# A change to a kernel

A Trainium2 kernel in raw Bass. Each change is traced through the code before it is run; then its result is given, and at the end why.

## The inputs

From the reference program:

~~~python
D_MODEL = 1024
BATCH = 1
SEQ = 256
DEPTH = 1
HEAD_DIM = 64
DSWA_PATTERNS = ((128, 1), (512, 4), (2048, 16))
DSWA_HEADS_PER_GROUP = 4
DSWA_GROUPS = len(DSWA_PATTERNS)
DSWA_HEADS = DSWA_GROUPS * DSWA_HEADS_PER_GROUP
FOX_HEADS = 8
ATTN_BLOCK = 128
NUM_BUCKETS = 32
MAX_DISTANCE = 2048
N_EXPERTS = 32
TOP_K = 4
D_FF_EXPERT = D_MODEL
SWIGLU_LIMIT = 7.0
SWIGLU_ALPHA = 1.702
EXPERT_BLOCK = 256
RMS_EPS = 1e-6
NEG_INF = -1e30
DSWA_WIDTH = DSWA_HEADS * HEAD_DIM
DSWA_OUT_WIDTH = DSWA_HEADS_PER_GROUP * HEAD_DIM
FOX_WIDTH = FOX_HEADS * HEAD_DIM
IN_PROJ_WIDTH = 3 * DSWA_WIDTH + 3 * FOX_WIDTH + FOX_HEADS + 2 * D_MODEL
kernel_name = "hybrid_dilated_fox_moe_layer"
_drawn_inputs = setup_inputs
def setup_inputs(seed: int = 0) -> dict:
    key = jax.random.key(seed)
    ks = jax.random.split(key, 20)
    f32 = jnp.float32
    nrm = lambda k, shape, s: jax.random.normal(k, shape, f32) * s
    return {
        "x": nrm(ks[0], (BATCH, SEQ, D_MODEL), 1.0),
        "ln1_g": 1.0 + nrm(ks[1], (DEPTH, D_MODEL), 0.02),
        "w_in": nrm(ks[2], (DEPTH, D_MODEL, IN_PROJ_WIDTH), D_MODEL ** -0.5),
        "b_forget": jnp.linspace(1.0, 6.0, FOX_HEADS, dtype=f32)[None, :] + nrm(ks[3], (DEPTH, FOX_HEADS), 0.1),
        "b_gate": nrm(ks[4], (DEPTH, 2 * D_MODEL), 0.1),
        "q_norm_a": 1.0 + nrm(ks[5], (DEPTH, HEAD_DIM), 0.02),
        "k_norm_a": 1.0 + nrm(ks[6], (DEPTH, HEAD_DIM), 0.02),
        "q_norm_b": 1.0 + nrm(ks[7], (DEPTH, HEAD_DIM), 0.02),
        "k_norm_b": 1.0 + nrm(ks[8], (DEPTH, HEAD_DIM), 0.02),
        "rel_bias": nrm(ks[9], (NUM_BUCKETS, DSWA_HEADS), 0.5),
        "w_branch_a": nrm(ks[10], (DEPTH, DSWA_OUT_WIDTH, D_MODEL), DSWA_OUT_WIDTH ** -0.5),
        "w_branch_b": nrm(ks[11], (DEPTH, FOX_WIDTH, D_MODEL), FOX_WIDTH ** -0.5),
        "w_out": nrm(ks[12], (DEPTH, D_MODEL, D_MODEL), D_MODEL ** -0.5),
        "ln2_g": 1.0 + nrm(ks[13], (DEPTH, D_MODEL), 0.02),
        "w_router": nrm(ks[14], (DEPTH, D_MODEL, N_EXPERTS), D_MODEL ** -0.5),
        "b_router": nrm(ks[15], (DEPTH, N_EXPERTS), 0.01),
        "w_gate_up": nrm(ks[16], (DEPTH, N_EXPERTS, D_MODEL, 2 * D_FF_EXPERT), D_MODEL ** -0.5),
        "b_gate_up": nrm(ks[17], (DEPTH, N_EXPERTS, 2 * D_FF_EXPERT), 0.01),
        "w_down": nrm(ks[18], (DEPTH, N_EXPERTS, D_FF_EXPERT, D_MODEL), D_FF_EXPERT ** -0.5),
        "b_down": nrm(ks[19], (DEPTH, N_EXPERTS, D_MODEL), 0.01),
    }
def setup_inputs(seed=0):
    import zlib
    import numpy as np
    out = dict(_drawn_inputs(seed))
    spreads = {}
    factors = {'ln1_g': 2.784,
     'b_gate': 2.881,
     'q_norm_a': 6.904,
     'k_norm_a': 4.896,
     'q_norm_b': 7.674,
     'k_norm_b': 3.592,
     'b_gate_up': 23.79,
     'b_down': 27.471,
     'ln2_g': 2.683,
     'b_router': 4.064}
    for name, (base, spread) in spreads.items():
        noise = np.random.default_rng([zlib.crc32(name.encode()), seed]).standard_normal(out[name].shape)
        drawn = base * np.exp(spread * noise) if base else spread * noise
        out[name] = __import__('jax').numpy.asarray(drawn.astype(out[name].dtype))
    for name, factor in factors.items():
        out[name] = (out[name] * factor).astype(out[name].dtype)
    return out
~~~

## The kernel

This version passes the check below. Parts that the changes do not touch are left out, as marked.

~~~python
from contextlib import ExitStack
import numpy as np
import concourse.bass as bass
from concourse import mybir
F32 = mybir.dt.float32
I32 = mybir.dt.int32
U32 = mybir.dt.uint32
ALU = mybir.AluOpType
ACT = mybir.ActivationFunctionType
AX_X = mybir.AxisListType.X
P = 128
D = 1024
SEQ = 256
TT = SEQ // P
KB = D // P
HD = 64
GROUPS, SLOTHEADS = 3, 4
AH = GROUPS * SLOTHEADS
AW = AH * HD
FH = 8
FW = FH * HD
EPS = 1e-6
NEG = -1e30
NB = 32
NE = 32
TOPK = 4
LIMIT, ALPHA = 7.0, 1.702
SLOTS = 64
MAXPASS = SEQ // SLOTS
BIG = 10000.0
RING = 6
SLOT = 4096
BANK = 512
QKW = 2 * AW + 2 * FW
VW = AW + FW
IN_CHUNKS = [
# ... lines 37 to 49 left out
NQK = 6
NIN = len(IN_CHUNKS)
NSMALL = 12
GATE0 = 8
QK_BATCHES = [(0, 4, 0), (4, 2, 0), (6, 4, 1), (10, 2, 1), (12, 4, 2), (16, 4, 3)]
FLIP_AT = 2
TOEP = 2 * P + P
PAIRS = ([("a", t, s) for t in range(TT) for s in (0, 2)]
         + [("b", t, s) for t in range(TT) for s in (0, 2, 4, 6)])
NPAIR = len(PAIRS)
NPA = 2 * TT
NU = 2 * NPAIR
NUA = 2 * NPA
def keys(p):
    return (PAIRS[p][1] + 1) * P
def width(p):
    return keys(p) * (GROUPS if PAIRS[p][0] == "a" else 1)
def blocks(p):
    kind, t, _ = PAIRS[p]
    return [(i, g, k) for i in range(2) for g in range(GROUPS if kind == "a" else 1) for k in range(t + 1)]
PIECES = [(p, blocks(p)[n:n + 4]) for p in range(NPAIR) for n in range(0, len(blocks(p)), 4)]
NGATE = TT * (NIN - GATE0)
def attention_order():
    order, filled = [], 0
    def fill(count):
        nonlocal filled
        for _ in range(min(count, NGATE * KB - filled)):
            order.append(("fill", filled))
            filled += 1
# ... lines 79 to 86 left out
        for i, (v, _) in enumerate(PIECES):
# ... lines 88 to 95 left out
ATTENTION = attention_order()
def build(nc, a, out):
    with ExitStack() as ctx:
        def sb(name, shape, dt=F32):
            return ctx.enter_context(nc.sbuf_tensor(name, shape, dt))
        def sem(name):
            return ctx.enter_context(nc.semaphore(name))
        ring = [sb(f"ring{i}", [P, SLOT]) for i in range(RING)]
        ps = [ctx.enter_context(nc.psum_tensor(f"ps{i}", [P, 2 * BANK], F32)) for i in range(4)]
        def bank(i):
            return ps[i // 2][:, (i % 2) * BANK:(i % 2 + 1) * BANK]
        xres = sb("xres", [P, TT, D])
        reg_n = sb("reg_n", [P, TT * D])
        reg_t = sb("reg_t", [P, KB * SEQ])
        reg_a = sb("reg_a", [P, TT * QKW])
        reg_b = sb("reg_b", [P, TT * QKW])
        vals = sb("vals", [P, TT, VW])
        gates = sb("gates", [P, TT, 2 * D])
        reg_r = sb("reg_r", [P, AH * SEQ])
        h = reg_n[:, :].rearrange("p (t d) -> p t d", t=TT)
        gate_bias = reg_n[:, :]
        merged = h
        xflat = xres[:, :, :].rearrange("p t d -> p (t d)")
# ... lines 119 to 121 left out
        hT = reg_t[:, :].rearrange("p (k s) -> p k s", k=KB)
        oT = reg_t[:, 0:6 * SEQ].rearrange("p (k s) -> p k s", k=6)
        qk = reg_a[:, :].rearrange("p (t d) -> p t d", t=TT)
        sq = reg_b[:, 2048:2048 + TT * BANK].rearrange("p (t d) -> p t d", t=TT)
        qkT = reg_b[:, :].rearrange("p (k s) -> p k s", k=QKW // P)
        mT = reg_b[:, 0:KB * SEQ].rearrange("p (k s) -> p k s", k=KB)
        bgu = reg_b[:, 2048:4096]
        bdown = reg_b[:, 4096:5120]
        toep = reg_r[:, :].rearrange("p (h c) -> p h c", h=AH)
        prod = reg_r[:, 0:2048].rearrange("p (i b c) -> p i b c", i=2, b=2)
        onehot = reg_b[0:NB, 0:TOEP]
        rmask = reg_b[0:AH, TOEP:2 * TOEP]
        rrow = reg_b[0:AH, 2 * TOEP:3 * TOEP]
        rel = reg_b[0:NB, 3 * TOEP:3 * TOEP + AH]
        vflat = vals[:, :, :].rearrange("p t d -> p (t d)")
# ... lines 137 to 139 left out
        GT = vflat[0:NE, 2 * hw:2 * hw + SEQ]
        logits, mask, G, posm = (vflat[:, 3 * hw + i * TT * NE:3 * hw + (i + 1) * TT * NE]
                                 .rearrange("p (t e) -> p t e", t=TT) for i in range(4))
        at = [0]
        def take(n):
            at[0] += n
            assert at[0] <= TT * QKW
            return reg_a[:, at[0] - n:at[0]]
        probs = [take(2 * GROUPS * SEQ).rearrange("p (i c) -> p i c", i=2) for _ in range(2)]
        probsT = [take(BANK) for _ in range(4)]
        at[0] = 0
        xT = take(KB * SLOTS).rearrange("p (k s) -> p k s", k=KB)
        glu_g, glu_u, glu_s, mid = [take(2 * P) for _ in range(4)]
        midT = take(4 * P).rearrange("p (j b s) -> p j b s", j=2, b=2)
        yb = take(BANK)
        pick = take(TT * SLOTS).rearrange("p (t s) -> p t s", t=TT)
        gpick = take(TT * P).rearrange("p (t s) -> p t s", t=TT)
        gpickT = take(TT * P)
        sel_e = take(SLOTS)
        cols = take(5)
        take(3)
        table = take(5 * (MAXPASS * NE + 1)).rearrange("p (e c) -> p e c", c=5)
        zeros = h[:, 0, 0:SEQ]
        ident = sb("ident", [P, P])
        anti = sb("anti", [P, P])
        ones = sb("ones", [P, P])
# ... lines 166 to 169 left out
        slot_no = sb("slot_no", [P, P])
# ... lines 171 to 198 left out
        cmax = sb("cmax", [P, 1])
        over = sb("over", [P, MAXPASS - 1])
        more = sb("more", [P, 1])
        counts = sb("counts", [P, 2], I32)
        scratch = nc.dram_tensor("rel_rows", [AH * TOEP], F32, kind="Internal")
        landed = [sem(f"landed{i}") for i in range(RING)]
        used = sem("used")
        x_in, g1_in, rel_op_in, small_in = sem("x_in"), sem("g1_in"), sem("rel_op_in"), sem("small_in")
        gbias_in, ebias_in, x2_in = sem("gbias_in"), sem("ebias_in"), sem("x2_in")
# ... lines 208 to 220 left out
        oT_ps, oT_act, oT_dve, br_ps, br_mul, merged_ok = (sem(n) for n in (
            "oT_ps", "oT_act", "oT_dve", "br_ps", "br_mul", "merged_ok"))
        mT_ps, mT_ok, wo_ps, x1_ok = (sem(n) for n in ("mT_ps", "mT_ok", "wo_ps", "x1_ok"))
# ... lines 224 to 226 left out
            "lg_ps", "lg_ok", "tops", "topm", "gexp2", "rt", "mask_ok"))
        pos_ps, GT_ps, GT_ok, tab_ok, cnt_ok = (sem(n) for n in ("pos_ps", "GT_ps", "GT_ok", "tab_ok", "cnt_ok"))
        zero_ok = sem("zero_ok")
        col_ok, pick_ok, xg_ps, xg_ok, gp_ps, gp_ok = (sem(n) for n in (
            "col_ok", "pick_ok", "xg_ps", "xg_ok", "gp_ps", "gp_ok"))
        gu_ps, g_ok, sig_ok, u_ok, ug_ok, mid_ok, midT_ps, midT_ok = (sem(n) for n in (
            "gu_ps", "g_ok", "sig_ok", "u_ok", "ug_ok", "mid_ok", "midT_ps", "midT_ok"))
        dn_ps, yb_ok, scat = sem("dn_ps"), sem("yb_ok"), sem("scat")
        fin, stored = sem("fin"), sem("stored")
        n_pre = NIN + 4
        lands = [[16 * (i // RING + 1)] for i in range(n_pre)]
        extra = {NIN % RING: NIN}
        def landing(n):
            s = n % RING
            return 16 * (n // RING + 1) + (16 if s in extra and n >= extra[s] else 0)
        pre_land = [max([landing(n) for n in range(n_pre) if n % RING == s]) for s in range(RING)]
        PER = 6
        def eslot(c):
            return (n_pre + c) % RING
        w_in = a["w_in"][0]
        def expert_load(eng, e, c):
            slot = ring[eslot(c)]
            if c < 4:
                j, kh = c // 2, c % 2
                src = a["w_gate_up"][0][bass.ds(e, 1)].rearrange(
                    "o (p k) (w j c) -> p (o k) w j c", k=KB, w=2, j=2)[:, kh * 4:kh * 4 + 4, :, j, :]
                dst = slot[:, :].rearrange("p (k w c) -> p k w c", k=4, w=2)
                for w in range(2):
                    eng.dma_start(dst[:, :, w, :], src[:, :, w, :]).then_inc(landed[eslot(c)], 16)
            else:
                kh = c - 4
                src = a["w_down"][0][bass.ds(e, 1)].rearrange("o (k p) c -> p (o k) c", p=P)[:, kh * 4:kh * 4 + 4, :]
                eng.dma_start(slot[:, :].rearrange("p (k c) -> p k c", k=4), src).then_inc(landed[eslot(c)], 16)
        def eland(c):
            return 32 if c < 4 else 16
        block = ctx.enter_context(nc.Block())
        @block.sync
        def _(sp):
            for t in range(TT):
                sp.dma_start(xres[:, t, :], a["x"][0, t * P:(t + 1) * P, :]).then_inc(x_in, 16)
            for n, (c0, w, _) in enumerate(IN_CHUNKS):
                if n >= RING:
                    sp.wait_ge(proj, 2 * (n - RING + 1))
                sp.dma_start(ring[n % RING][:, 0:KB * w].rearrange("p (k c) -> p k c", k=KB),
                             w_in.rearrange("(p k) c -> p k c", k=KB)[:, :, c0:c0 + w]).then_inc(landed[n % RING], 16)
            def in_chunk_read(n):
                if n < GATE0:
                    sp.wait_ge(proj, 2 * (n + 1))
                else:
                    sp.wait_ge(gate_ps, TT * (n - GATE0 + 1))
            wbr = [(NIN, 0, a["w_branch_a"][0], 0, 2), (NIN, 2, a["w_branch_b"][0], 0, 2),
                   (NIN + 1, 0, a["w_branch_b"][0], 2, 2), (NIN + 2, 0, a["w_out"][0], 0, 4),
                   (NIN + 3, 0, a["w_out"][0], 4, 4)]
            for n, k0, w, b0, nb in wbr:
                in_chunk_read(n - RING)
                sp.dma_start(ring[n % RING][:, k0 * D:(k0 + nb) * D].rearrange("p (k c) -> p k c", k=nb),
                             w.rearrange("(k p) c -> p k c", p=P)[:, b0:b0 + nb, :]).then_inc(landed[n % RING], 16)
            for c in range(PER):
                if c < 2:
                    in_chunk_read(NIN - 2 + c)
                elif c < 4:
                    sp.wait_ge(br_ps, 2 * TT)
                else:
                    sp.wait_ge(wo_ps, 2 * TT)
                if c == 2:
                    sp.wait_ge(oT_ps, 2)
                    for t in range(TT):
                        sp.dma_start(xres[:, t, :], a["x"][0, t * P:(t + 1) * P, :]).then_inc(x2_in, 16)
                expert_load(sp, 0, c)
            def refill(t, e):
                for c in range(PER):
                    if c in (0, 2, 4):
                        sp.wait_ge(used, t * 3 + (c // 2 - 2))
                    elif c < 4:
                        sp.wait_ge(gu_ps, t * 2 + (c // 2 - 1))
                    else:
                        sp.wait_ge(dn_ps, t)
                    expert_load(sp, e, c)
            with sp.Fori(1, NE) as e:
                refill(e, e)
            sp.wait_ge(cnt_ok, 3)
            passes = sp.value_load(counts[0:1, 1:2], min_val=1, max_val=MAXPASS)
            with sp.If(passes > 1):
                with sp.Fori(1, passes) as q:
                    with sp.Fori(0, NE) as e:
                        refill(q * NE + e, e)
            for t in range(TT):
                sp.wait_ge(fin, t + 1)
                sp.dma_start(out[0, t * P:(t + 1) * P, :], xres[:, t, :]).then_inc(stored, 16)
            sp.wait_ge(stored, 16 * TT)
        @block.gpsimd
        def _(pool):
            pool.memset(ones[:, :], 1.0).then_inc(consts, 1)
            pool.memset(zeros, 0.0).then_inc(consts, 1)
            pool.wait_ge(consts, 2)
            pool.affine_select(out=ident[:, :], in_=zeros[:, 0:P], compare_op=ALU.not_equal, fill=1.0, base=0,
                               pattern=[[-1, P]], channel_multiplier=1).then_inc(consts, 1)
            pool.affine_select(out=tri_le[:, :], in_=ones[:, :], compare_op=ALU.is_ge, fill=0.0, base=0,
                               pattern=[[1, P]], channel_multiplier=-1).then_inc(consts, 1)
            pool.affine_select(out=tri_lt[:, :], in_=ones[:, :], compare_op=ALU.is_gt, fill=0.0, base=0,
                               pattern=[[1, P]], channel_multiplier=-1).then_inc(consts, 1)
            pool.affine_select(out=causal[:, :], in_=zeros, compare_op=ALU.is_ge, fill=NEG, base=P,
                               pattern=[[-1, SEQ]], channel_multiplier=1).then_inc(consts, 1)
            pool.iota(iota_i[:, :], pattern=[[0, 2], [1, SLOTS]], base=0, channel_multiplier=0).then_inc(consts, 1)
            pool.iota(exp_i[:, :], pattern=[[1, NE]], base=0, channel_multiplier=0).then_inc(consts, 1)
            pool.iota(thr_i[:, :], pattern=[[SLOTS, MAXPASS - 1]], base=SLOTS, channel_multiplier=0).then_inc(consts, 1)
            pool.wait_ge(consts, 9)
            pool.tensor_copy(slot_no[:, :], iota_i[:, :]).then_inc(consts, 1)
            pool.tensor_copy(exp_no[:, :], exp_i[:, :]).then_inc(consts, 1)
            pool.tensor_copy(thr[:, :], thr_i[:, :]).then_inc(consts, 1)
            pool.affine_select(out=anti[:, :], in_=zeros[:, 0:P], compare_op=ALU.not_equal, fill=1.0, base=1 - P,
                               pattern=[[1, P]], channel_multiplier=1).then_inc(consts, 1)
            for c in range(NQK):
                s0, w, _, d0 = [x for x in IN_CHUNKS[c][2] if x[2] == "qk"][0]
                for t in range(TT):
                    pool.wait_ge((ev_act, ev_dve)[t], c + 1)
                    if c:
                        pool.wait_ge(qsum, TT * c)
                    q = qk[:, t, d0:d0 + w]
                    pool.tensor_tensor(sq[:, t, 0:w], q, q, ALU.mult).then_inc(qsq, 1)
            pool.wait_ge(gbias_in, 16)
            for i in range(NGATE):
                pool.wait_ge(gate_raw, i + 1)
                o = (i // TT) * BANK
                g = gates[:, i % TT, o:o + BANK]
                pool.tensor_tensor(g, g, gate_bias[:, o:o + BANK], ALU.add).then_inc(gate_z, 1)
            pool.wait_ge(tab_ok, 1)
            pool.wait_ge(cnt_ok, 3)
            steps = pool.value_load(counts[0:1, 0:1], min_val=NE, max_val=MAXPASS * NE)
            def select(t, first):
                pool.tensor_copy(cols, table[:, bass.ds(t, 1), :].rearrange("p o c -> p (o c)")).then_inc(col_ok, 1)
                pool.wait_ge(col_ok, t + 1)
                if not first:
                    pool.wait_ge(xg_ps, t)
                    pool.wait_ge(gp_ps, t)
                    pool.wait_ge(gu_ps, 2 * t)
                pool.tensor_tensor(sel_e, ones[:, 0:SLOTS], cols[:, 4:5].to_broadcast([P, SLOTS]), ALU.mult)
                for tt in range(TT):
                    pool.tensor_scalar(pick[:, tt, :], slot_no[:, 0:SLOTS], cols[:, tt:tt + 1], None, ALU.is_equal)
                for tt in range(TT):
                    last = pool.tensor_scalar(gpick[:, tt, :], slot_no[:, :], cols[:, tt:tt + 1],
                                              cols[:, 2 + tt:3 + tt], ALU.is_equal, ALU.mult)
                last.then_inc(pick_ok, 1)
            select(0, True)
            with pool.Fori(0, steps) as t:
                pool.wait_ge(pick_ok, t + 1)
                select(t + 1, False)
        @block.scalar
        def _(act):
            act.dma_start(g1[:, :], a["ln1_g"][0].rearrange("(p k) -> p k", k=KB)).then_inc(g1_in, 16)
            for dst, src in ((rel, a["rel_bias"]), (onehot, a["bucket_onehot"]), (rmask, a["reach_mask"])):
                act.dma_start(dst, src).then_inc(rel_op_in, 16)
            small = [
                (fbias[:, :], a["b_forget"][0:1, :].to_broadcast([P, FH])),
# ... lines 381 to 460 left out
                               accum_out=esum[:, t:t + 1]).then_inc(gexp2, 1)
            act.wait_ge(GT_ps, 1)
            act.activation(GT, bank(5)[0:NE, 0:SEQ], ACT.Copy).then_inc(GT_ok, 1)
            act.wait_ge(cnt_ok, 3)
            steps = act.value_load(counts[0:1, 0:1], min_val=NE, max_val=MAXPASS * NE)
            act.wait_ge(gp_ps, 1)
            act.activation(gpickT, bank(7)[:, 0:TT * P], ACT.Copy).then_inc(gp_ok, 1)
            with act.Fori(0, steps) as t:
                for j in range(2):
                    act.wait_ge(g_ok, 2 * t + j + 1)
                    act.activation(glu_s, glu_g, ACT.Sigmoid, scale=ALPHA).then_inc(sig_ok, 1)
                for j in range(2):
                    act.wait_ge(midT_ps, 2 * t + j + 1)
                    act.activation(midT[:, j, :, :].rearrange("p b s -> p (b s)"), bank(7)[:, 0:2 * P],
                                   ACT.Copy).then_inc(midT_ok, 1)
                act.wait_ge(dn_ps, t + 1)
                act.activation(yb, bank(6), ACT.Copy).then_inc(yb_ok, 1)
                act.wait_ge(gp_ps, t + 2)
                act.wait_ge(scat, t + 1)
                act.activation(gpickT, bank(7)[:, 0:TT * P], ACT.Copy).then_inc(gp_ok, 1)
        @block.vector
        def _(dve):
            dve.memset(bdown[:, :], 0.0)
            dve.wait_ge(sq1, TT)
            dve.tensor_scalar(stat[:, 1, :], stat[:, 0, :], 1.0 / D, EPS, ALU.mult, ALU.add).then_inc(var1, 1)
            dve.wait_ge(std1, 1)
            dve.reciprocal(stat[:, 3, :], stat[:, 2, :]).then_inc(rstd1, 1)
# ... lines 488 to 665 left out
            last.then_inc(tab_ok, 1)
            dve.wait_ge(cnt_ok, 1)
            dve.tensor_scalar(over[:, :], thr[:, :], cmax[:, 0:1], None, ALU.is_lt).then_inc(rt, 1)
            dve.wait_ge(rt, 9)
            dve.tensor_reduce(more[:, :], over[:, :], AX_X, ALU.add).then_inc(rt, 1)
            dve.wait_ge(rt, 10)
            dve.tensor_scalar(counts[:, 0:1], more[:, :], float(NE), float(NE), ALU.mult, ALU.add).then_inc(cnt_ok, 1)
            dve.tensor_scalar(counts[:, 1:2], more[:, :], 1.0, None, ALU.add).then_inc(cnt_ok, 1)
            def gathered(t):
                dve.wait_ge(xg_ps, t + 1)
                dve.tensor_tensor(xT, bank(7).rearrange("p (k s) -> p k s", k=KB),
                                  g2[:, :].unsqueeze(2).to_broadcast([P, KB, SLOTS]), ALU.mult).then_inc(xg_ok, 1)
            dve.wait_ge(cnt_ok, 3)
            steps = dve.value_load(counts[0:1, 0:1], min_val=NE, max_val=MAXPASS * NE)
            gathered(0)
            with dve.Fori(0, steps) as t:
                for j in range(2):
                    dve.wait_ge(gu_ps, 2 * t + j + 1)
                    if j:
                        dve.wait_ge(mid_ok, 2 * t + 1)
# ... lines 686 to 693 left out
                    if j:
                        dve.wait_ge(midT_ps, 2 * t + 1)
                    dve.tensor_tensor(mid, glu_u, glu_s, ALU.mult).then_inc(mid_ok, 1)
                gathered(t + 1)
            dve.wait_ge(scat, steps)
            for t in range(TT):
                dve.tensor_tensor(xres[:, t, :], ps[t][:, :], xres[:, t, :], ALU.add).then_inc(fin, 1)
        @block.tensor
        def _(pe):
            dma_done = lambda n: pe.wait_ge(landed[n % RING], landing(n))
            pe.wait_ge(consts, 3)
            for i in range(4):
# ... lines 706 to 785 left out
            def turn(n):
                p, bs = PIECES[n]
                pe.wait_ge(pr_ok, 2 * p + 2)
                if n:
                    pe.wait_ge(pT_ok, n)
                for m, (i, g, k) in enumerate(bs):
                    o = g * keys(p) + k * P
                    last = pe.transpose(bank(4)[:, m * P:(m + 1) * P], probs[p % 2][:, i, o:o + P], ident[:, :])
                last.then_inc(pT_ps, 1)
# ... lines 795 to 848 left out
            for i in range(2 * TT):
                t, n = i // 2, i % 2
                pe.wait_ge(mT_ok, t + 1)
                for k in range(KB):
                    w = ring[(NIN + 2 + k // 4) % RING]
                    last = pe.matmul(bank(4 + i), mT[:, k, t * P:(t + 1) * P],
                                     w[:, (k % 4) * D + n * BANK:(k % 4) * D + (n + 1) * BANK],
                                     start=(k == 0), stop=(k == KB - 1))
                last.then_inc(wo_ps, 1)
            for i in range(4):
                t, half = i // 2, i % 2
# ... lines 860 to 886 left out
            def gather(t):
                pe.wait_ge(pick_ok, t + 1)
                for k in range(KB):
                    for tt in range(TT):
                        last = pe.matmul(bank(7)[:, k * SLOTS:(k + 1) * SLOTS],
                                         hn[:, tt, :].rearrange("p (q k) -> p k q", k=KB)[:, k, :], pick[:, tt, :],
                                         start=(tt == 0), stop=(tt == TT - 1))
                last.then_inc(xg_ps, 1)
            def turn_gates(t):
                pe.wait_ge(xg_ok, t + 1)
                for tt in range(TT):
                    last = pe.transpose(bank(7)[:, tt * P:(tt + 1) * P], gpick[:, tt, :], ident[:, :])
                last.then_inc(gp_ps, 1)
            def turn_mid(t, j):
                pe.wait_ge(mid_ok, 2 * t + j + 1)
                if j:
                    pe.wait_ge(midT_ok, 2 * t + 1)
                for b in range(2):
                    last = pe.transpose(bank(7)[:, b * P:(b + 1) * P], mid[:, b * P:(b + 1) * P], ident[:, :])
                last.then_inc(midT_ps, 1)
            def chunk(t, c):
                pe.wait_ge(landed[eslot(c)], t * eland(c) + (pre_land[eslot(c)] + eland(c)))
            def down(t, half):
                chunk(t, 4 + half)
                pe.wait_ge(midT_ok, 2 * t + half + 1)
                w = ring[eslot(4 + half)]
                for k in range(4):
                    for n in range(2):
                        last = pe.matmul(bank(6)[n * SLOTS:(n + 1) * SLOTS, :],
                                         midT[:, half, k % 2, (k // 2) * SLOTS:(k // 2 + 1) * SLOTS],
                                         w[:, k * D + n * BANK:k * D + (n + 1) * BANK],
                                         start=(half == 0 and k == 0), stop=(half == 1 and k == 3))
                last.then_inc((used, dn_ps)[half], 1)
            pe.wait_ge(cnt_ok, 3)
            steps = pe.value_load(counts[0:1, 0:1], min_val=NE, max_val=MAXPASS * NE)
            gather(0)
            turn_gates(0)
            with pe.Fori(0, steps) as t:
                pe.wait_ge(xg_ok, t + 1)
                for j in range(2):
                    gu = bank(4 + j)
                    for n in range(2):
                        pe.matmul(gu[n * SLOTS:(n + 1) * SLOTS, :], sel_e,
                                  bgu.rearrange("p (w j n c) -> p w j n c", w=2, j=2, n=2)[:, :, j, n, :],
                                  start=True, stop=False)
                    for kh in range(2):
                        chunk(t, 2 * j + kh)
                        w = ring[eslot(2 * j + kh)][:, :].rearrange("p (k w n c) -> p k w n c", k=4, w=2, n=2)
                        for k in range(4):
                            for n in range(2):
                                last = pe.matmul(gu[n * SLOTS:(n + 1) * SLOTS, :], xT[:, 4 * kh + k, :],
                                                 w[:, k, :, n, :], start=False, stop=(kh == 1 and k == 3))
                        if kh == 0:
                            last.then_inc(used, 1)
                    last.then_inc(gu_ps, 1)
                pe.wait_ge(gp_ok, t + 1)
                turn_mid(t, 0)
                down(t, 0)
                turn_mid(t, 1)
                down(t, 1)
                pe.wait_ge(midT_ok, 2 * t + 2)
                gather(t + 1)
                pe.wait_ge(yb_ok, t + 1)
                for tt in range(TT):
                    for n in range(2):
                        last = pe.matmul(bank(2 * tt + n), gpickT[n * SLOTS:(n + 1) * SLOTS, tt * P:(tt + 1) * P],
                                         yb[n * SLOTS:(n + 1) * SLOTS, :], start=False, stop=False,
                                         skip_group_check=True)
                last.then_inc(scat, 1)
                turn_gates(t + 1)
def _tables():
    max_exact, max_distance = NB // 2, 2048
    dist = 2 * P - 1 - np.arange(TOEP)
    n = np.maximum(dist, 0)
    large = max_exact + (np.log(np.maximum(n, 1).astype(np.float64) / max_exact) / np.log(max_distance / max_exact)
                         * (NB - max_exact)).astype(np.int64)
    bucket = np.where(n < max_exact, n, np.minimum(large, NB - 1))
    onehot = ((np.arange(NB)[:, None] == bucket[None, :]) & (dist >= 0)[None, :]).astype(np.float32)
    reach = np.zeros((AH, TOEP), np.float32)
    for g, (window, dilation) in enumerate(((128, 1), (512, 4), (2048, 16))):
        ok = (dist >= 0) & (dist % dilation == 0) & (dist <= window)
        reach[g * SLOTHEADS:(g + 1) * SLOTHEADS] = np.where(ok, 0.0, NEG)
    return onehot, reach
_INS = ["x", "ln1_g", "w_in", "b_forget", "b_gate", "q_norm_a", "k_norm_a", "q_norm_b", "k_norm_b", "rel_bias",
        "w_branch_a", "w_branch_b", "w_out", "ln2_g", "w_router", "b_router", "w_gate_up", "b_gate_up", "w_down",
        "b_down"]
def kernel(**inputs):
# ... lines 974 to 981 left out
    for name, v in given.items():
        arrays[f"in_{name}"] = v
        args[name] = nc.dram_tensor(f"in_{name}", v.shape, _mybir.dt.from_np(v.dtype), kind="ExternalInput").ap()
    out = nc.dram_tensor("out_0", (1, SEQ, D), F32, kind="ExternalOutput").ap()
# ... lines 986 to 989 left out
~~~

## The check

Each version is built for the chip and then run in the instruction-level simulator with its race detector on. The run must end, and the outputs must be finite and agree with the reference within bounds. A version can fail by a data race, a semaphore race, a deadlock, NaN or inf, wrong values, a read of memory that it has not written, or a refusal by the build. The simulator fills memory that was never written with NaN and refuses most reads of bytes that still belong to an earlier tile.

## Change 1, to the kernel above

~~~diff
--- before.py
+++ after.py
@@ -29,6 +29,7 @@
 MAXPASS = SEQ // SLOTS
 BIG = 10000.0
 RING = 6
+EXTRA = 3
 SLOT = 4096
 BANK = 512
 QKW = 2 * AW + 2 * FW
@@ -112,6 +113,8 @@
         vals = sb("vals", [P, TT, VW])
         gates = sb("gates", [P, TT, 2 * D])
         reg_r = sb("reg_r", [P, AH * SEQ])
+        slots = [r[:, :] for r in ring]
+        slots += [reg_b[:, 0:SLOT], gates[:, :, :].rearrange("p t d -> p (t d)"), reg_a[:, 0:SLOT]]
         h = reg_n[:, :].rearrange("p (t d) -> p t d", t=TT)
         gate_bias = reg_n[:, :]
         merged = h
@@ -124,11 +127,11 @@
         qk = reg_a[:, :].rearrange("p (t d) -> p t d", t=TT)
         sq = reg_b[:, 2048:2048 + TT * BANK].rearrange("p (t d) -> p t d", t=TT)
         qkT = reg_b[:, :].rearrange("p (k s) -> p k s", k=QKW // P)
-        mT = reg_b[:, 0:KB * SEQ].rearrange("p (k s) -> p k s", k=KB)
-        bgu = reg_b[:, 2048:4096]
-        bdown = reg_b[:, 4096:5120]
+        mT = hT
+        bgu = reg_r[:, 0:2 * D]
+        bdown = reg_r[:, 2 * D:3 * D]
         toep = reg_r[:, :].rearrange("p (h c) -> p h c", h=AH)
-        prod = reg_r[:, 0:2048].rearrange("p (i b c) -> p i b c", i=2, b=2)
+        prod = reg_a[:, 0:2048].rearrange("p (i b c) -> p i b c", i=2, b=2)
         onehot = reg_b[0:NB, 0:TOEP]
         rmask = reg_b[0:AH, TOEP:2 * TOEP]
         rrow = reg_b[0:AH, 2 * TOEP:3 * TOEP]
@@ -147,18 +150,16 @@
             return reg_a[:, at[0] - n:at[0]]
         probs = [take(2 * GROUPS * SEQ).rearrange("p (i c) -> p i c", i=2) for _ in range(2)]
         probsT = [take(BANK) for _ in range(4)]
-        at[0] = 0
-        xT = take(KB * SLOTS).rearrange("p (k s) -> p k s", k=KB)
-        glu_g, glu_u, glu_s, mid = [take(2 * P) for _ in range(4)]
-        midT = take(4 * P).rearrange("p (j b s) -> p j b s", j=2, b=2)
-        yb = take(BANK)
-        pick = take(TT * SLOTS).rearrange("p (t s) -> p t s", t=TT)
-        gpick = take(TT * P).rearrange("p (t s) -> p t s", t=TT)
-        gpickT = take(TT * P)
-        sel_e = take(SLOTS)
-        cols = take(5)
-        take(3)
-        table = take(5 * (MAXPASS * NE + 1)).rearrange("p (e c) -> p e c", c=5)
+        xT = reg_t[:, 0:KB * SLOTS].rearrange("p (k s) -> p k s", k=KB)
+        glu_g, glu_u, glu_s, mid = (reg_t[:, i * 2 * P:(i + 1) * 2 * P] for i in range(2, 6))
+        midT = reg_t[:, 12 * P:16 * P].rearrange("p (j b s) -> p j b s", j=2, b=2)
+        yb = vflat[:, 1024:1536]
+        gpick = vflat[:, 1536:1792].rearrange("p (t s) -> p t s", t=TT)
+        gpickT = vflat[:, 1792:2048]
+        pick = reg_b[:, SLOT:SLOT + TT * SLOTS].rearrange("p (t s) -> p t s", t=TT)
+        sel_e = reg_b[:, SLOT + 128:SLOT + 256].rearrange("p (u s) -> p u s", u=2)
+        cols = reg_b[:, SLOT + 256:SLOT + 261]
+        table = reg_b[:, SLOT + 264:SLOT + 264 + 5 * (MAXPASS * NE + 1)].rearrange("p (e c) -> p e c", c=5)
         zeros = h[:, 0, 0:SEQ]
         ident = sb("ident", [P, P])
         anti = sb("anti", [P, P])
@@ -199,9 +200,9 @@
         cmax = sb("cmax", [P, 1])
         over = sb("over", [P, MAXPASS - 1])
         more = sb("more", [P, 1])
-        counts = sb("counts", [P, 2], I32)
+        counts = sb("counts", [P, 3], I32)
         scratch = nc.dram_tensor("rel_rows", [AH * TOEP], F32, kind="Internal")
-        landed = [sem(f"landed{i}") for i in range(RING)]
+        landed = [sem(f"landed{i}") for i in range(RING + EXTRA)]
         used = sem("used")
         x_in, g1_in, rel_op_in, small_in = sem("x_in"), sem("g1_in"), sem("rel_op_in"), sem("small_in")
         gbias_in, ebias_in, x2_in = sem("gbias_in"), sem("ebias_in"), sem("x2_in")
@@ -227,8 +228,8 @@
             "lg_ps", "lg_ok", "tops", "topm", "gexp2", "rt", "mask_ok"))
         pos_ps, GT_ps, GT_ok, tab_ok, cnt_ok = (sem(n) for n in ("pos_ps", "GT_ps", "GT_ok", "tab_ok", "cnt_ok"))
         zero_ok = sem("zero_ok")
-        col_ok, pick_ok, xg_ps, xg_ok, gp_ps, gp_ok = (sem(n) for n in (
-            "col_ok", "pick_ok", "xg_ps", "xg_ok", "gp_ps", "gp_ok"))
+        col_ok, pick_ok, gpick_ok, xg_ps, xg_ok, gp_ps, gp_ok = (sem(n) for n in (
+            "col_ok", "pick_ok", "gpick_ok", "xg_ps", "xg_ok", "gp_ps", "gp_ok"))
         gu_ps, g_ok, sig_ok, u_ok, ug_ok, mid_ok, midT_ps, midT_ok = (sem(n) for n in (
             "gu_ps", "g_ok", "sig_ok", "u_ok", "ug_ok", "mid_ok", "midT_ps", "midT_ok"))
         dn_ps, yb_ok, scat = sem("dn_ps"), sem("yb_ok"), sem("scat")
@@ -239,24 +240,24 @@
         def landing(n):
             s = n % RING
             return 16 * (n // RING + 1) + (16 if s in extra and n >= extra[s] else 0)
-        pre_land = [max([landing(n) for n in range(n_pre) if n % RING == s]) for s in range(RING)]
+        pre_land = [max([landing(n) for n in range(n_pre) if n % RING == s]) for s in range(RING)] + [0] * EXTRA
         PER = 6
-        def eslot(c):
-            return (n_pre + c) % RING
+        def eslot(c, odd):
+            return RING + c if odd and c < EXTRA else (n_pre + c) % RING
         w_in = a["w_in"][0]
-        def expert_load(eng, e, c):
-            slot = ring[eslot(c)]
+        def expert_load(eng, e, c, odd):
+            slot, done = slots[eslot(c, odd)], landed[eslot(c, odd)]
             if c < 4:
                 j, kh = c // 2, c % 2
                 src = a["w_gate_up"][0][bass.ds(e, 1)].rearrange(
                     "o (p k) (w j c) -> p (o k) w j c", k=KB, w=2, j=2)[:, kh * 4:kh * 4 + 4, :, j, :]
-                dst = slot[:, :].rearrange("p (k w c) -> p k w c", k=4, w=2)
+                dst = slot.rearrange("p (k w c) -> p k w c", k=4, w=2)
                 for w in range(2):
-                    eng.dma_start(dst[:, :, w, :], src[:, :, w, :]).then_inc(landed[eslot(c)], 16)
+                    eng.dma_start(dst[:, :, w, :], src[:, :, w, :]).then_inc(done, 16)
             else:
                 kh = c - 4
                 src = a["w_down"][0][bass.ds(e, 1)].rearrange("o (k p) c -> p (o k) c", p=P)[:, kh * 4:kh * 4 + 4, :]
-                eng.dma_start(slot[:, :].rearrange("p (k c) -> p k c", k=4), src).then_inc(landed[eslot(c)], 16)
+                eng.dma_start(slot.rearrange("p (k c) -> p k c", k=4), src).then_inc(done, 16)
         def eland(c):
             return 32 if c < 4 else 16
         block = ctx.enter_context(nc.Block())
@@ -281,39 +282,57 @@
                 in_chunk_read(n - RING)
                 sp.dma_start(ring[n % RING][:, k0 * D:(k0 + nb) * D].rearrange("p (k c) -> p k c", k=nb),
                              w.rearrange("(k p) c -> p k c", p=P)[:, b0:b0 + nb, :]).then_inc(landed[n % RING], 16)
-            for c in range(PER):
-                if c < 2:
-                    in_chunk_read(NIN - 2 + c)
-                elif c < 4:
-                    sp.wait_ge(br_ps, 2 * TT)
-                else:
-                    sp.wait_ge(wo_ps, 2 * TT)
-                if c == 2:
-                    sp.wait_ge(oT_ps, 2)
-                    for t in range(TT):
-                        sp.dma_start(xres[:, t, :], a["x"][0, t * P:(t + 1) * P, :]).then_inc(x2_in, 16)
-                expert_load(sp, 0, c)
-            def refill(t, e):
-                for c in range(PER):
-                    if c in (0, 2, 4):
-                        sp.wait_ge(used, t * 3 + (c // 2 - 2))
-                    elif c < 4:
-                        sp.wait_ge(gu_ps, t * 2 + (c // 2 - 1))
-                    else:
-                        sp.wait_ge(dn_ps, t)
-                    expert_load(sp, e, c)
-            with sp.Fori(1, NE) as e:
-                refill(e, e)
-            sp.wait_ge(cnt_ok, 3)
+            for c in range(2):
+                in_chunk_read(NIN - 2 + c)
+                expert_load(sp, 0, c, False)
+            sp.wait_ge(oT_ps, 2)
+            expert_load(sp, 1, 0, True)
+            for t in range(TT):
+                sp.dma_start(xres[:, t, :], a["x"][0, t * P:(t + 1) * P, :]).then_inc(x2_in, 16)
+            sp.wait_ge(br_ps, 2 * TT)
+            expert_load(sp, 0, 2, False)
+            expert_load(sp, 0, 3, False)
+            sp.wait_ge(merged_ok, 2 * TT)
+            expert_load(sp, 1, 1, True)
+            expert_load(sp, 1, 2, True)
+            sp.wait_ge(wo_ps, 2 * TT)
+            expert_load(sp, 0, 4, False)
+            expert_load(sp, 0, 5, False)
+            def load_first(t, e, odd):
+                sp.wait_ge(used, t * 3 - 5)
+                expert_load(sp, e, 0, odd)
+                sp.wait_ge(gu_ps, t * 2 - 3)
+                expert_load(sp, e, 1, odd)
+                sp.wait_ge(used, t * 3 - 4)
+                expert_load(sp, e, 2, odd)
+            def load_last(t, e):
+                sp.wait_ge(gu_ps, t * 2)
+                expert_load(sp, e, 3, False)
+                sp.wait_ge(used, t * 3)
+                expert_load(sp, e, 4, False)
+                sp.wait_ge(dn_ps, t)
+                expert_load(sp, e, 5, False)
+            with sp.Fori(0, (NE - 2) // 2) as i:
+                for u in range(2):
+                    load_first(i * 2 + (u + 2), i * 2 + (u + 2), u == 1)
+                    load_last(i * 2 + (u + 1), i * 2 + (u + 1))
+            load_last(NE - 1, NE - 1)
+            sp.wait_ge(cnt_ok, 4)
             passes = sp.value_load(counts[0:1, 1:2], min_val=1, max_val=MAXPASS)
             with sp.If(passes > 1):
                 with sp.Fori(1, passes) as q:
-                    with sp.Fori(0, NE) as e:
-                        refill(q * NE + e, e)
-            for t in range(TT):
-                sp.wait_ge(fin, t + 1)
-                sp.dma_start(out[0, t * P:(t + 1) * P, :], xres[:, t, :]).then_inc(stored, 16)
-            sp.wait_ge(stored, 16 * TT)
+                    load_first(q * NE, 0, False)
+                    load_first(q * NE + 1, 1, True)
+                    load_last(q * NE, 0)
+                    with sp.Fori(0, (NE - 2) // 2) as i:
+                        for u in range(2):
+                            load_first(q * NE + i * 2 + (u + 2), i * 2 + (u + 2), u == 1)
+                            load_last(q * NE + i * 2 + (u + 1), i * 2 + (u + 1))
+                    load_last(q * NE + (NE - 1), NE - 1)
+            for t in range(TT):
+                sp.wait_ge(fin, 2 * t + 1)
+                sp.dma_start(out[0, t * P:(t + 1) * P, 0:BANK], xres[:, t, 0:BANK]).then_inc(stored, 16)
+            sp.wait_ge(stored, 16 * 2 * TT)
         @block.gpsimd
         def _(pool):
             pool.memset(ones[:, :], 1.0).then_inc(consts, 1)
@@ -351,26 +370,28 @@
                 g = gates[:, i % TT, o:o + BANK]
                 pool.tensor_tensor(g, g, gate_bias[:, o:o + BANK], ALU.add).then_inc(gate_z, 1)
             pool.wait_ge(tab_ok, 1)
-            pool.wait_ge(cnt_ok, 3)
-            steps = pool.value_load(counts[0:1, 0:1], min_val=NE, max_val=MAXPASS * NE)
-            def select(t, first):
+            pool.wait_ge(cnt_ok, 4)
+            pairs = pool.value_load(counts[0:1, 2:3], min_val=NE // 2, max_val=MAXPASS * NE // 2)
+            def select(t, odd, first):
                 pool.tensor_copy(cols, table[:, bass.ds(t, 1), :].rearrange("p o c -> p (o c)")).then_inc(col_ok, 1)
                 pool.wait_ge(col_ok, t + 1)
                 if not first:
                     pool.wait_ge(xg_ps, t)
                     pool.wait_ge(gp_ps, t)
-                    pool.wait_ge(gu_ps, 2 * t)
-                pool.tensor_tensor(sel_e, ones[:, 0:SLOTS], cols[:, 4:5].to_broadcast([P, SLOTS]), ALU.mult)
+                pool.tensor_tensor(sel_e[:, odd, :], ones[:, 0:SLOTS], cols[:, 4:5].to_broadcast([P, SLOTS]), ALU.mult)
                 for tt in range(TT):
-                    pool.tensor_scalar(pick[:, tt, :], slot_no[:, 0:SLOTS], cols[:, tt:tt + 1], None, ALU.is_equal)
+                    last = pool.tensor_scalar(pick[:, tt, :], slot_no[:, 0:SLOTS], cols[:, tt:tt + 1], None,
+                                              ALU.is_equal)
+                last.then_inc(pick_ok, 1)
                 for tt in range(TT):
                     last = pool.tensor_scalar(gpick[:, tt, :], slot_no[:, :], cols[:, tt:tt + 1],
                                               cols[:, 2 + tt:3 + tt], ALU.is_equal, ALU.mult)
-                last.then_inc(pick_ok, 1)
-            select(0, True)
-            with pool.Fori(0, steps) as t:
-                pool.wait_ge(pick_ok, t + 1)
-                select(t + 1, False)
+                last.then_inc(gpick_ok, 1)
+            select(0, 0, True)
+            with pool.Fori(0, pairs) as i:
+                for u in range(2):
+                    pool.wait_ge(gpick_ok, i * 2 + (u + 1))
+                    select(i * 2 + (u + 1), 1 - u, False)
         @block.scalar
         def _(act):
             act.dma_start(g1[:, :], a["ln1_g"][0].rearrange("(p k) -> p k", k=KB)).then_inc(g1_in, 16)
@@ -461,7 +482,7 @@
                                accum_out=esum[:, t:t + 1]).then_inc(gexp2, 1)
             act.wait_ge(GT_ps, 1)
             act.activation(GT, bank(5)[0:NE, 0:SEQ], ACT.Copy).then_inc(GT_ok, 1)
-            act.wait_ge(cnt_ok, 3)
+            act.wait_ge(cnt_ok, 4)
             steps = act.value_load(counts[0:1, 0:1], min_val=NE, max_val=MAXPASS * NE)
             act.wait_ge(gp_ps, 1)
             act.activation(gpickT, bank(7)[:, 0:TT * P], ACT.Copy).then_inc(gp_ok, 1)
@@ -471,16 +492,18 @@
                     act.activation(glu_s, glu_g, ACT.Sigmoid, scale=ALPHA).then_inc(sig_ok, 1)
                 for j in range(2):
                     act.wait_ge(midT_ps, 2 * t + j + 1)
-                    act.activation(midT[:, j, :, :].rearrange("p b s -> p (b s)"), bank(7)[:, 0:2 * P],
+                    act.activation(midT[:, j, :, :].rearrange("p b s -> p (b s)"), bank(7)[:, 2 * j * P:2 * (j + 1) * P],
                                    ACT.Copy).then_inc(midT_ok, 1)
                 act.wait_ge(dn_ps, t + 1)
                 act.activation(yb, bank(6), ACT.Copy).then_inc(yb_ok, 1)
                 act.wait_ge(gp_ps, t + 2)
-                act.wait_ge(scat, t + 1)
+                act.wait_ge(scat, t * 4 + 4)
                 act.activation(gpickT, bank(7)[:, 0:TT * P], ACT.Copy).then_inc(gp_ok, 1)
+            for t in range(TT):
+                act.wait_ge(fin, 2 * t + 2)
+                act.dma_start(out[0, t * P:(t + 1) * P, BANK:D], xres[:, t, BANK:D]).then_inc(stored, 16)
         @block.vector
         def _(dve):
-            dve.memset(bdown[:, :], 0.0)
             dve.wait_ge(sq1, TT)
             dve.tensor_scalar(stat[:, 1, :], stat[:, 0, :], 1.0 / D, EPS, ALU.mult, ALU.add).then_inc(var1, 1)
             dve.wait_ge(std1, 1)
@@ -671,11 +694,12 @@
             dve.wait_ge(rt, 10)
             dve.tensor_scalar(counts[:, 0:1], more[:, :], float(NE), float(NE), ALU.mult, ALU.add).then_inc(cnt_ok, 1)
             dve.tensor_scalar(counts[:, 1:2], more[:, :], 1.0, None, ALU.add).then_inc(cnt_ok, 1)
+            dve.tensor_scalar(counts[:, 2:3], more[:, :], NE / 2, NE / 2, ALU.mult, ALU.add).then_inc(cnt_ok, 1)
             def gathered(t):
                 dve.wait_ge(xg_ps, t + 1)
-                dve.tensor_tensor(xT, bank(7).rearrange("p (k s) -> p k s", k=KB),
+                dve.tensor_tensor(xT, bank(4).rearrange("p (k s) -> p k s", k=KB),
                                   g2[:, :].unsqueeze(2).to_broadcast([P, KB, SLOTS]), ALU.mult).then_inc(xg_ok, 1)
-            dve.wait_ge(cnt_ok, 3)
+            dve.wait_ge(cnt_ok, 4)
             steps = dve.value_load(counts[0:1, 0:1], min_val=NE, max_val=MAXPASS * NE)
             gathered(0)
             with dve.Fori(0, steps) as t:
@@ -695,9 +719,11 @@
                         dve.wait_ge(midT_ps, 2 * t + 1)
                     dve.tensor_tensor(mid, glu_u, glu_s, ALU.mult).then_inc(mid_ok, 1)
                 gathered(t + 1)
-            dve.wait_ge(scat, steps)
-            for t in range(TT):
-                dve.tensor_tensor(xres[:, t, :], ps[t][:, :], xres[:, t, :], ALU.add).then_inc(fin, 1)
+            for i in range(2 * TT):
+                dve.wait_ge(scat, steps * 4 + (i - 3))
+                t, n = i // 2, i % 2
+                xs = xres[:, t, n * BANK:(n + 1) * BANK]
+                dve.tensor_tensor(xs, bank(i), xs, ALU.add).then_inc(fin, 1)
         @block.tensor
         def _(pe):
             dma_done = lambda n: pe.wait_ge(landed[n % RING], landing(n))
@@ -850,7 +876,7 @@
                 t, n = i // 2, i % 2
                 pe.wait_ge(mT_ok, t + 1)
                 for k in range(KB):
-                    w = ring[(NIN + 2 + k // 4) % RING]
+                    w = slots[(NIN + 2 + k // 4) % RING]
                     last = pe.matmul(bank(4 + i), mT[:, k, t * P:(t + 1) * P],
                                      w[:, (k % 4) * D + n * BANK:(k % 4) * D + (n + 1) * BANK],
                                      start=(k == 0), stop=(k == KB - 1))
@@ -888,28 +914,29 @@
                 pe.wait_ge(pick_ok, t + 1)
                 for k in range(KB):
                     for tt in range(TT):
-                        last = pe.matmul(bank(7)[:, k * SLOTS:(k + 1) * SLOTS],
+                        last = pe.matmul(bank(4)[:, k * SLOTS:(k + 1) * SLOTS],
                                          hn[:, tt, :].rearrange("p (q k) -> p k q", k=KB)[:, k, :], pick[:, tt, :],
                                          start=(tt == 0), stop=(tt == TT - 1))
                 last.then_inc(xg_ps, 1)
             def turn_gates(t):
-                pe.wait_ge(xg_ok, t + 1)
+                pe.wait_ge(gpick_ok, t + 1)
                 for tt in range(TT):
                     last = pe.transpose(bank(7)[:, tt * P:(tt + 1) * P], gpick[:, tt, :], ident[:, :])
                 last.then_inc(gp_ps, 1)
             def turn_mid(t, j):
-                pe.wait_ge(mid_ok, 2 * t + j + 1)
-                if j:
-                    pe.wait_ge(midT_ok, 2 * t + 1)
+                pe.wait_ge(mid_ok, t * 2 + (j + 1))
                 for b in range(2):
-                    last = pe.transpose(bank(7)[:, b * P:(b + 1) * P], mid[:, b * P:(b + 1) * P], ident[:, :])
+                    last = pe.transpose(bank(7)[:, (2 * j + b) * P:(2 * j + b + 1) * P], mid[:, b * P:(b + 1) * P],
+                                        ident[:, :])
                 last.then_inc(midT_ps, 1)
-            def chunk(t, c):
-                pe.wait_ge(landed[eslot(c)], t * eland(c) + (pre_land[eslot(c)] + eland(c)))
-            def down(t, half):
-                chunk(t, 4 + half)
-                pe.wait_ge(midT_ok, 2 * t + half + 1)
-                w = ring[eslot(4 + half)]
+            def chunk(i, u, c):
+                s = eslot(c, u == 1)
+                uses = i + 1 if c < EXTRA else i * 2 + (u + 1)
+                pe.wait_ge(landed[s], uses * eland(c) + pre_land[s])
+            def down(i, u, half):
+                chunk(i, u, 4 + half)
+                pe.wait_ge(midT_ok, i * 4 + (2 * u + half + 1))
+                w = slots[eslot(4 + half, u == 1)]
                 for k in range(4):
                     for n in range(2):
                         last = pe.matmul(bank(6)[n * SLOTS:(n + 1) * SLOTS, :],
@@ -917,43 +944,43 @@
                                          w[:, k * D + n * BANK:k * D + (n + 1) * BANK],
                                          start=(half == 0 and k == 0), stop=(half == 1 and k == 3))
                 last.then_inc((used, dn_ps)[half], 1)
-            pe.wait_ge(cnt_ok, 3)
-            steps = pe.value_load(counts[0:1, 0:1], min_val=NE, max_val=MAXPASS * NE)
+            pe.wait_ge(cnt_ok, 4)
+            pairs = pe.value_load(counts[0:1, 2:3], min_val=NE // 2, max_val=MAXPASS * NE // 2)
             gather(0)
             turn_gates(0)
-            with pe.Fori(0, steps) as t:
-                pe.wait_ge(xg_ok, t + 1)
-                for j in range(2):
-                    gu = bank(4 + j)
-                    for n in range(2):
-                        pe.matmul(gu[n * SLOTS:(n + 1) * SLOTS, :], sel_e,
-                                  bgu.rearrange("p (w j n c) -> p w j n c", w=2, j=2, n=2)[:, :, j, n, :],
-                                  start=True, stop=False)
-                    for kh in range(2):
-                        chunk(t, 2 * j + kh)
-                        w = ring[eslot(2 * j + kh)][:, :].rearrange("p (k w n c) -> p k w n c", k=4, w=2, n=2)
-                        for k in range(4):
-                            for n in range(2):
-                                last = pe.matmul(gu[n * SLOTS:(n + 1) * SLOTS, :], xT[:, 4 * kh + k, :],
-                                                 w[:, k, :, n, :], start=False, stop=(kh == 1 and k == 3))
-                        if kh == 0:
-                            last.then_inc(used, 1)
-                    last.then_inc(gu_ps, 1)
-                pe.wait_ge(gp_ok, t + 1)
-                turn_mid(t, 0)
-                down(t, 0)
-                turn_mid(t, 1)
-                down(t, 1)
-                pe.wait_ge(midT_ok, 2 * t + 2)
-                gather(t + 1)
-                pe.wait_ge(yb_ok, t + 1)
-                for tt in range(TT):
-                    for n in range(2):
-                        last = pe.matmul(bank(2 * tt + n), gpickT[n * SLOTS:(n + 1) * SLOTS, tt * P:(tt + 1) * P],
-                                         yb[n * SLOTS:(n + 1) * SLOTS, :], start=False, stop=False,
-                                         skip_group_check=True)
-                last.then_inc(scat, 1)
-                turn_gates(t + 1)
+            with pe.Fori(0, pairs) as i:
+                for u in range(2):
+                    t = i * 2 + u
+                    pe.wait_ge(xg_ok, t + 1)
+                    for j in range(2):
+                        gu = bank(4 + j)
+                        for n in range(2):
+                            pe.matmul(gu[n * SLOTS:(n + 1) * SLOTS, :], sel_e[:, u, :],
+                                      bgu.rearrange("p (w j n c) -> p w j n c", w=2, j=2, n=2)[:, :, j, n, :],
+                                      start=True, stop=False)
+                        for kh in range(2):
+                            chunk(i, u, 2 * j + kh)
+                            w = slots[eslot(2 * j + kh, u == 1)].rearrange("p (k w n c) -> p k w n c", k=4, w=2, n=2)
+                            for k in range(4):
+                                for n in range(2):
+                                    last = pe.matmul(gu[n * SLOTS:(n + 1) * SLOTS, :], xT[:, 4 * kh + k, :],
+                                                     w[:, k, :, n, :], start=False, stop=(kh == 1 and k == 3))
+                            if kh == 0:
+                                last.then_inc(used, 1)
+                        last.then_inc(gu_ps, 1)
+                    pe.wait_ge(gp_ok, t + 1)
+                    turn_mid(t, 0)
+                    gather(t + 1)
+                    turn_mid(t, 1)
+                    for half in range(2):
+                        down(i, u, half)
+                    turn_gates(t + 1)
+                    pe.wait_ge(yb_ok, t + 1)
+                    for tt in range(TT):
+                        for n in range(2):
+                            pe.matmul(bank(2 * tt + n), gpickT[n * SLOTS:(n + 1) * SLOTS, tt * P:(tt + 1) * P],
+                                      yb[n * SLOTS:(n + 1) * SLOTS, :], start=False, stop=False,
+                                      skip_group_check=True).then_inc(scat, 1)
 def _tables():
     max_exact, max_distance = NB // 2, 2048
     dist = 2 * P - 1 - np.arange(TOEP)
~~~

### Trace

1. Hunks in order.
- `EXTRA = 3`; `slots` adds `reg_b[:, 0:SLOT]`, all of `gates` and `reg_a[:, 0:SLOT]` as slots 6, 7 and 8.
- `mT` becomes `hT`; `bgu` and `bdown` move to `reg_r`; `prod` moves to `reg_a`.
- `xT`, `glu_*`, `mid`, `midT` move to `reg_t`; `yb`, `gpick`, `gpickT` to `vals`; `pick`, `sel_e` (now two halves), `cols`, `table` to the tail of `reg_b`.
- `counts` gains a column, `landed` three semaphores, and `gpick_ok` is new.
- SP: odd experts' chunks 0 to 2 use slots 6 to 8; the output stores are split with ACT.
- Pool: `select` loses its `gu_ps` wait and increments `pick_ok` and `gpick_ok` separately.
- ACT: midT reads `bank(7)[:, 2*j*P:2*(j+1)*P]`; `scat` counts by 4.
- DVE: the `bdown` memset goes, `cnt_ok` reaches 4, `gathered` reads bank 4, and the final add goes bank by bank.
- PE: `gather` writes bank 4 and moves between the two `turn_mid` calls; `turn_mid` loses its `midT_ok` wait; `turn_gates` precedes the scatter.

2. Do the new views fit? `reg_t` has 2048 columns: xT 0:512, four glu tiles 512:1536, midT 1536:2048. `reg_b` has 2*2560 = 5120: slot 6 is 0:4096, pick 4096:4224, sel_e 4224:4352, cols 4352:4357, table 4360:5005. `vals` has 2560, and gpickT ends at 2048. `reg_r` has 3072, filled by bgu and bdown. Each view is in range and these new views are disjoint.

3. Who held those bytes? Slot 6 covers qkT, read for scores; its load waits `oT_ps` 2. Slots 7 and 8 cover gates and probs/prod, and load after `merged_ok` 4. The producers and the bias loads lie in omitted lines, so the exact wait before bgu lands over toep cannot be checked. bgu is contracted over 128 partitions while the selector is one-hot; finite rows times zero contribute nothing. For xT, `gathered(0)` waits `xg_ps`, which follows PE's earlier reads of `reg_t`.

4. SP counts. `used` gives 3t+1, 3t+2, 3t+3 at expert t. At t=2, `load_first` waits used 1, gu_ps 1, used 2: exactly expert 0's reads of chunks 0, 1, 2. At t=3 the waits are 4, 3, 5, expert 1's reads of slots 6 to 8. `load_last(1)` waits gu_ps 2, used 3, dn_ps 1, expert 0's last reads. The Fori has 15 trips: its last loads first chunks of 30 and 31 and last chunks of 29 and 30; `load_last(31)` follows. Pass q=1 begins with `load_first(32, 0, False)`, waiting used 91 = 3*30+1, which is right.

5. Landing counts. For chunks 0 to 2 the wait is `(i+1)*32 + pre_land`, with pre_land 0 for the extra slots. Chunk 3 is loaded for each expert, giving `(2i+u+1)*32`, and chunks 4 and 5 give 16 per expert. These match `uses`; a slot is not refilled before its prior landing has been consumed.

6. Pool. `select(t+1)` writes the other `sel_e` half. Could PE still read that half for t-1? It waits `xg_ps` t+1, from `gather(t)`, which PE issues after expert t-1's bias matmuls. The Trainium skill's TensorE page states that MATMULs complete in program order. `pick` waits the same semaphore, `gpick` waits `gp_ps`, and `cols` is overwritten only after `gpick_ok`. The reuse is closed.

7. Bank 4. `gather(t+1)` writes it while gu j=0 lived there. `turn_mid(t, 0)` first waits `mid_ok` 2t+1, and mid j=0 comes from both halves of that bank. The details of the reads are partly omitted, but the product needs both. The next gu write waits `xg_ok` t+2, after `gathered` read the bank. DVE may be reading bank 5 meanwhile; that is another bank.

8. Is there a cycle? At t=0, `gather(1)` needs `pick_ok` 2, whose select needs `xg_ps` 1 and `gp_ps` 1, both done before the loop. `turn_mid(0,1)` needs mid j=1, which needs `midT_ps` 1, already issued. `turn_gates(1)` needs `gpick_ok` 2. ACT waits gp_ps 2 and scat 4 after yb, while PE waits only `yb_ok` before the scatter. At the last trip `select(steps)` supplies both picks. Nothing waits on a later instruction.

9. Bank 7. `turn_mid(t, 0)` writes columns 0:256 and increments `midT_ps` to 2t+1. ACT then executes the copy of `bank(7)[:, 0:256]` and only then increments `midT_ok`. On PE, `turn_mid(t, 1)` writes columns 256:512 of the same bank. Its only wait is `pe.wait_ge(mid_ok, t * 2 + (j + 1))`; the removed line was `pe.wait_ge(midT_ok, 2 * t + 1)`.

10. Does `mid_ok` 2t+2 imply the copy is done? For t=0, DVE's second mid waits `midT_ps` 1 and uses glu_s from the second Sigmoid. ACT issues both Sigmoids before either midT copy, so `sig_ok` 2 precedes the copy. `gather(1)` waits `pick_ok` 2, from Pool, which depends on no midT copy. The first wait on `midT_ok` is inside `down`, after `turn_mid(0,1)`. So nothing orders ACT's read of bank 7 with PE's write to bank 7, over all partitions.

11. Are disjoint columns enough? The Trainium skill's PSUM page says two engines on one bank and quadrant collide even at disjoint columns, and that the guard must be by bank. The 16 gather matmuls give ACT time, but no semaphore turns that into order. The bytes themselves do not overlap, so a detector that goes only by bytes would see nothing. The same pair recurs for every t.

12. Other bank reuse. `turn_gates(t+1)` follows `down`, which waited midT_ok 2t+2, so both ACT copies are done. `turn_mid(t+1, 0)` follows gp_ok t+2. Bank 6 is rewritten after `yb_ok`. yb and gpickT are rewritten after `dn_ps` and `scat` 4t+4.

13. Tail. Bank i's last increment is 4*(steps-1)+i+1 = 4*steps+i-3, the DVE wait. The split stores wait fin 2t+1 and 2t+2; four stores reach 64, which SP awaits.

14. The counts, the slots and the progress of the loops hold. The one printed unordered pair is ACT's midT copy against PE's second mid transpose in bank 7, present on every trip. Values should stay right, so the forecast is a PSUM bank conflict reported as a data race, tempered by the possibility that the check sees only overlapping bytes or actual overlap in time.

Verdict before the run: it fails with a data race (chance of passing: 42 in 100).

### Result

The version failed with a data race.

~~~text
PsumBankConflict: PSUM bank conflict (core 0): PE WRITE(ps3) and the earlier Activation READ(ps3) both use PSUM bank 7, partitions 0-31, and nothing orders them: the earlier instruction is Activation instruction #115 and engine PE is only synchronized with Activation instructions through #114.
Prior Instruction I-892 : ACT Activation wait:S[midT_ps]>=R[Activation_tmp_883] out=[dt.float32@reg_t_set+1536:[[2048, 128], [1, 256]]] in=[dt.float32@ps3_set+512:[[1024, 128], [1, 256]], 0, 1, 0] func=ActivationFunctionType.Copy  update:S[midT_ok]++1
Current Instruction I-2158 :  PE Matmult wait:S[mid_ok]>=R[PE_tmp_2155] out=[dt.float32@ps3_set+768:[[1024, 128], [1, 128]]] in=[dt.float32@ident_set:[[128, 128], [1, 128]], dt.float32@reg_t_set+1280:[[2048, 128], [1, 128]]] start_tensor_calc=True stop_tensor_calc=True is_transpose=True tile_size=(128, 128) tile_position=(0, 0) 
~~~

## Why change 1 failed

Another version passed the same check. Against the failing version:

~~~diff
--- before.py
+++ after.py
@@ -232,7 +232,8 @@
             "col_ok", "pick_ok", "gpick_ok", "xg_ps", "xg_ok", "gp_ps", "gp_ok"))
         gu_ps, g_ok, sig_ok, u_ok, ug_ok, mid_ok, midT_ps, midT_ok = (sem(n) for n in (
             "gu_ps", "g_ok", "sig_ok", "u_ok", "ug_ok", "mid_ok", "midT_ps", "midT_ok"))
-        dn_ps, yb_ok, scat = sem("dn_ps"), sem("yb_ok"), sem("scat")
+        dn_ps, yb_ok = sem("dn_ps"), sem("yb_ok")
+        scat = [sem(f"scat{i}") for i in range(2 * TT)]
         fin, stored = sem("fin"), sem("stored")
         n_pre = NIN + 4
         lands = [[16 * (i // RING + 1)] for i in range(n_pre)]
@@ -497,7 +498,7 @@
                 act.wait_ge(dn_ps, t + 1)
                 act.activation(yb, bank(6), ACT.Copy).then_inc(yb_ok, 1)
                 act.wait_ge(gp_ps, t + 2)
-                act.wait_ge(scat, t * 4 + 4)
+                act.wait_ge(scat[3], t + 1)
                 act.activation(gpickT, bank(7)[:, 0:TT * P], ACT.Copy).then_inc(gp_ok, 1)
             for t in range(TT):
                 act.wait_ge(fin, 2 * t + 2)
@@ -720,7 +721,7 @@
                     dve.tensor_tensor(mid, glu_u, glu_s, ALU.mult).then_inc(mid_ok, 1)
                 gathered(t + 1)
             for i in range(2 * TT):
-                dve.wait_ge(scat, steps * 4 + (i - 3))
+                dve.wait_ge(scat[i], steps)
                 t, n = i // 2, i % 2
                 xs = xres[:, t, n * BANK:(n + 1) * BANK]
                 dve.tensor_tensor(xs, bank(i), xs, ALU.add).then_inc(fin, 1)
@@ -925,6 +926,8 @@
                 last.then_inc(gp_ps, 1)
             def turn_mid(t, j):
                 pe.wait_ge(mid_ok, t * 2 + (j + 1))
+                if j:
+                    pe.wait_ge(midT_ok, t * 2 + 1)
                 for b in range(2):
                     last = pe.transpose(bank(7)[:, (2 * j + b) * P:(2 * j + b + 1) * P], mid[:, b * P:(b + 1) * P],
                                         ident[:, :])
@@ -980,7 +983,7 @@
                         for n in range(2):
                             pe.matmul(bank(2 * tt + n), gpickT[n * SLOTS:(n + 1) * SLOTS, tt * P:(tt + 1) * P],
                                       yb[n * SLOTS:(n + 1) * SLOTS, :], start=False, stop=False,
-                                      skip_group_check=True).then_inc(scat, 1)
+                                      skip_group_check=True).then_inc(scat[2 * tt + n], 1)
 def _tables():
     max_exact, max_distance = NB // 2, 2048
     dist = 2 * P - 1 - np.arange(TOEP)
~~~

Both accesses are in PSUM bank 7. ACT's `act.activation(midT[:, j, :, :]...` reads `bank(7)[:, 2 * j * P:2 * (j + 1) * P]`. For j=0 that is `ps3_set+512`, 256 columns. PE's `turn_mid(t, 1)` writes from `ps3_set+768`, the next columns of the same bank.

Change 1 gave each half its own columns, dropped `pe.wait_ge(midT_ok, 2 * t + 1)` and moved `down(t, 0)`, whose own `midT_ok` wait also stood between the two transposes in the passing kernel, behind `turn_mid(t, 1)`. The remaining `mid_ok` wait reaches DVE's second product. That product needs `midT_ps` 2t+1 and the second Sigmoid, which ACT issues before the copy. So PE knows ACT only through #114 (likely that Sigmoid), while the copy is #115. `gather` between them waits only on Pool's `pick_ok`.

The deciding rule is in the message and in the Trainium skill's PSUM page: guard by bank and quadrant, not by address.

In the repair, `if j: pe.wait_ge(midT_ok, t * 2 + 1)` makes PE wait for the copy's completion. This cures the fault. The other differing lines split `scat` into one semaphore per bank; they order neither the midT copy nor the second transpose, and no message shows that they were needed.

A chip would be harmed whenever the two overlap: the page measured `PSUM_COLLISION`, status 1004 and mostly wrong reader data, even at disjoint columns. Whether the 16 gather matmuls always hide the overlap is not run.

The trace in hindsight. Steps 9 to 11 decided it: the removed `midT_ok` wait, the failed search for another order through `mid_ok`, and the rule by bank. The recounted numbers hold: 91 = 3*30+1, 15 trips, views ending at 5005 and 2048, 16 gather matmuls, 64 at the final store wait.

Step 14 is false for a chip in "Values should stay right": the PSUM page says a colliding reader mostly gets wrong data.

The result settles the doubt of steps 11 and 14: the check flags the pair by bank and partitions, without shared bytes. Step 3 rested on left-out lines for the bias loads and the selector's contents. The trace named no second fault.

To carry over. When a change splits a PSUM tile into separate columns and drops the wait that protected its reuse, check whether the columns share a bank: another engine's read of that bank still needs a completion wait before the matmul write.
